# A change to a kernel

A Trainium2 kernel in raw Bass. Each change is traced through the code before it is run; then its result is given, and at the end why.

## The inputs

From the reference program:

~~~python
D_MODEL = 1024
BATCH = 1
SEQ = 2048
DEPTH = 1
D_MIX = D_MODEL
HG_HEADS = 4
HG_DK = 128
HG_DV = 128
HG_WIDTH = HG_HEADS * HG_DV
HG_CHUNK = 64
AT_HEADS = 8
AT_HEAD_DIM = 64
AT_WIDTH = AT_HEADS * AT_HEAD_DIM
DILATED_PATTERNS = ((128, 1), (512, 4), (2048, 16))
ATT_BLOCK = 128
ROPE_THETA = 10000.0
NORM_EPS = 1e-6
IN_SPLITS = (HG_HEADS * HG_DK, HG_HEADS * HG_DK, HG_WIDTH, HG_WIDTH,
             AT_WIDTH, AT_WIDTH, AT_WIDTH, AT_WIDTH)
IN_COLS = sum(IN_SPLITS)
kernel_name = "hgrn2_dilated_attn_parallel_hybrid"
_drawn_inputs = setup_inputs
def setup_inputs(seed: int = 0) -> dict:
    key = jax.random.key(seed)
    ks = jax.random.split(key, 8)
    x = jax.random.normal(ks[0], (BATCH, SEQ, D_MODEL), jnp.float32)
    norm_w = 1.0 + 0.02 * jax.random.normal(ks[1], (DEPTH, D_MODEL), jnp.float32)
    w_in = jax.random.normal(ks[2], (DEPTH, D_MODEL, IN_COLS), jnp.float32) * D_MODEL ** -0.5
    hgrn_lb_logits = 0.5 * jax.random.normal(ks[3], (DEPTH + 1, HG_HEADS * HG_DK), jnp.float32)
    hg_norm_w = 1.0 + 0.02 * jax.random.normal(ks[4], (DEPTH, HG_HEADS * HG_DV), jnp.float32)
    w_out = jax.random.normal(ks[5], (DEPTH, D_MIX, D_MODEL), jnp.float32) * D_MIX ** -0.5
    final_norm_w = 1.0 + 0.02 * jax.random.normal(ks[6], (D_MODEL,), jnp.float32)
    return {"x": x, "norm_w": norm_w, "w_in": w_in, "hgrn_lb_logits": hgrn_lb_logits,
            "hg_norm_w": hg_norm_w, "w_out": w_out, "final_norm_w": final_norm_w}
def setup_inputs(seed=0):
    import zlib
    import numpy as np
    out = dict(_drawn_inputs(seed))
    spreads = {}
    factors = {'norm_w': 4.613, 'hgrn_lb_logits': 2.71, 'hg_norm_w': 7.514, 'final_norm_w': 2.738}
    for name, (base, spread) in spreads.items():
        noise = np.random.default_rng([zlib.crc32(name.encode()), seed]).standard_normal(out[name].shape)
        drawn = base * np.exp(spread * noise) if base else spread * noise
        out[name] = __import__('jax').numpy.asarray(drawn.astype(out[name].dtype))
    for name, factor in factors.items():
        out[name] = (out[name] * factor).astype(out[name].dtype)
    return out
~~~

## The kernel

This version passes the check below. Parts that the changes do not touch are left out, as marked.

~~~python
import itertools
from contextlib import ExitStack
import numpy as np
import concourse.bass as bass
from concourse import mybir
F32 = mybir.dt.float32
F32R = mybir.dt.float32r
I32 = mybir.dt.int32
ALU = mybir.AluOpType
ACT = mybir.ActivationFunctionType
P = 128
SEQ, D = 2048, 1024
KT_N = D // P
TILES = SEQ // P
HG_UNITS, AT_UNITS = 4, 4
DENSE = HG_UNITS
AT_BLOCKS = AT_UNITS * 4
AT_TILES = AT_UNITS * 16
HG_PIECES = 4 * (2 * HG_UNITS + 3)
GC = 256
PIECES = 4
X_SLOTS = 4
Q_SLOTS = 3
NEAR_SLOTS = 3
FAR_SLOTS = 6
AT_SLOTS = 3
MX_SLOTS = 4
BLOCKS = 4
BT = SEQ // BLOCKS
CH = BT // P
HD = 64
EPS = 1e-6
PARTS = 8
# ... lines 34 to 51 stand in the diff
        if n + 1 < AT_BLOCKS:
            groups += [("A", n + 1), ("B", n + 1)]
        groups.append(("Z", n))
# ... lines 55 to 58 left out
    index = 3 * n + {"A": -1, "B": 0, "Z": 4}[kind]
# ... lines 60 to 65 left out
    runs, kk, many = [], 0, tile // CH % BLOCKS + 1
    while kk < many:
        run = min(many - kk, FAR_SLOTS - far_slot(tile, kk) % FAR_SLOTS)
# ... lines 69 to 72 left out
    return sum(len(far_runs(z)) for z in range(tile % 2, tile + 1, 2))
def build(nc, x, w_groups, w_units, w_out, norm_w, gate_g, lb_logits, final_w, rope, near_mask, far_mask, tri_masks, out):
    vg_dram = nc.dram_tensor("values_gates", (HG_UNITS, SEQ, GC), F32, kind="Internal").ap()
    v_dram = nc.dram_tensor("values", (2, SEQ, GC), F32, kind="Internal").ap()
    mixed_dram = nc.dram_tensor("mixed", (SEQ, D // 2), F32, kind="Internal").ap()
# ... lines 78 to 80 left out
    with ExitStack() as ctx:
# ... lines 82 to 84 left out
        def sem(name):
            return ctx.enter_context(nc.semaphore(name))
        bank = [ctx.enter_context(nc.psum_tensor(f"bank{i}", [P, 512], F32)) for i in range(8)]
        U_HI, U_LO, W_AT, STAGE, IDENT, SG, VG, ROOM_AT, NW = 0, 16384, 32768, 40960, 41984, 42112, 42368, 42880, 57040
        ROOM = NW - ROOM_AT
        u_hi = at("u_hi", U_HI, [KT_N, SEQ], F32R)
        u_lo = at("u_lo", U_LO, [KT_N, SEQ], F32R)
        w_hi = [at(f"w_hi{s}", W_AT + 4096 * s, [KT_N, GC], F32R) for s in range(2)]
        w_lo = [at(f"w_lo{s}", W_AT + 4096 * s + 2048, [KT_N, GC], F32R) for s in range(2)]
        stage = [at(f"stage{s}", STAGE + 512 * s, [2, GC]) for s in range(2)]
        ident = at("ident", IDENT, [P])
# ... lines 96 to 114 left out
        lb_all, omlb_all = r.take(HG_UNITS), r.take(HG_UNITS)
        lb, omlb = r.take(1), r.take(1)
        lb_in, lb_tmp = r.take(2, HG_UNITS), r.take(HG_UNITS)
        half_neg = r.take(16)
        g_all = r.take(HG_UNITS + 1, P)
        g_cur = r.take(P)
        qb, kb, fb, Ab, Rb, Vb = (r.take(BT) for _ in range(6))
        sgq, osq = r.take(BT), r.take(BT)
        base_k, base_q, lev8, lev16, lev32, lev64 = (r.take(BT) for _ in range(6))
        q_in = r.take(BT)
        st = r.take(CH, P)
        k_tok = r.take(CH, P)
        states = [r.take(CH, P) for _ in range(2)]
        tot = {h: r.take(BT // h) for h in (8, 16, 32, 64, 128)}
        vg_blk = [r.take(CH, GC) for _ in range(2)]
        ms_o, rs_o = r.take(CH), r.take(CH)
# ... lines 131 to 155 left out
        r1, _ = take("r1", [BT])
        t2, t2_at = take("t2", [BT])
        t3, _ = take("t3", [BT])
# ... lines 159 to 161 left out
        far_v, _ = take("far_v", [FAR_SLOTS, P])
        near_v, _ = take("near_v", [NEAR_SLOTS, P])
        p_far, _ = take("p_far", [2, BT])
        far_m, _ = take("far_m", [BT])
        gate, _ = take("gate", [BT])
# ... lines 167 to 170 left out
        w16, _ = take("w16", [2, 2, CH])
# ... lines 172 to 201 left out
        lo_done, vz_ready, sig_done = sem("lo_done"), sem("vz_ready"), sem("sig_done")
        gate_done, gated, vg_stored0 = sem("gate_done"), sem("gated"), sem("vg_stored0")
        vg_stored1, q_ready, f_ready = sem("vg_stored1"), sem("q_ready"), sem("f_ready")
        sq_done, f_read, q_read = sem("sq_done"), sem("f_read"), sem("q_read")
        fk_ready, lev_ready, lev_mm = sem("fk_ready"), sem("lev_ready"), sem("lev_mm")
        lev_read, kt_mm, kt_read = sem("lev_read"), sem("kt_mm"), sem("kt_read")
        u_mm, st_ready, o_mm = sem("u_mm"), sem("st_ready"), sem("o_mm")
        osq_done, rs_done, out_done0 = sem("osq_done"), sem("rs_done"), sem("out_done0")
# ... lines 210 to 215 stand in the diff
        z_done, roped, qk_hi = sem("z_done"), sem("roped"), sem("qk_hi")
# ... lines 217 to 239 left out
        vg_stored = [vg_stored0, vg_stored1]
        vg_loaded = [vg_loaded0, vg_loaded1]
        out_stored = [out_stored0, out_stored1]
        fill = filler_parts()
        AHEAD = 12
# ... lines 245 to 268 left out
        def vz_bank(t, beside):
            return {"prologue": (bank[7], bank[0]), "hgrn": (bank[7], bank[4]), "dense": (bank[1], bank[2])}[beside][t % 2]
# ... lines 271 to 276 left out
        def _(sp):
            def after(semaphore, value):
                sp.wait_ge(semaphore, value)
                if not isinstance(value, int):
                    sp.sem_inc(passed_sp, 1)
            def load_piece(n, i):
                if not (isinstance(n, int) and 4 * n + i < 2):
                    after(lo_done, n * 4 + (i - 1))
                sp.dma_start(stage[i % 2][:, :, :],
                             w_groups[bass.ds(n, 1), :, 2 * i:2 * i + 2, :].rearrange("a p k c -> (a p) k c"))\
                    .then_inc(w_landed[i % 2], 16)
            def phase1_store(U, t, values=False):
                if values:
                    after(sig_done, U * 16 + (t + 1))
                    sp.dma_start(v_dram[U - HG_UNITS, t * P:(t + 1) * P, :], vg_tile[t % 2][:, :]).then_inc(vg_stored[t % 2], 16)
                    return
                after(gated, U * 16 + (t + 1))
                sp.dma_start(vg_dram[bass.ds(U, 1), t * P:(t + 1) * P, :].rearrange("a t c -> (a t) c"),
                             vg_tile[t % 2][:, :]).then_inc(vg_stored[t % 2], 16)
# ... lines 296 to 310 left out
            load_piece(0, 3)
            sp.dma_start(tri, tri_masks).then_inc(tri_landed, 16)
# ... lines 313 to 357 stand in the diff
                sp.dma_start(xr[t % MX_SLOTS][:, :], x[t * P:(t + 1) * P, :]).then_inc(xr_landed[t % MX_SLOTS], 16)
            def load_attended(t):
                sp.dma_start(at_in[t % AT_SLOTS][:, :, :],
# ... lines 361 to 514 left out
            for t in range(TILES - MX_SLOTS, TILES):
                after(fin_done, t + 1)
                sp.dma_start(out[t * P:(t + 1) * P, :], hh[t % 2][:, :]).then_inc(fin_stored[t % 2], 16)
            after(fin_stored[0], TILES // 2 * 16)
# ... lines 519 to 542 stand in the diff
                pe.wait_ge(xn_done, t + 1)
# ... lines 544 to 551 left out
            for t in range(TILES):
# ... lines 553 to 617 stand in the diff
                if part == 0:
                    if kind == "A":
                        pe.wait_ge(lo_done, HG_PIECES - 4 if v == 0 else unit_pieces(v)[2])
# ... lines 621 to 673 left out
            out_fill = [(t, half, k) for t, half in ((0, 0), (0, 1), (1, 0)) for k in range(KT_N)]
            def between(T, first, many):
                if T <= AT_TILES - 4:
# ... lines 677 to 685 stand in the diff
                    pe.wait_ge(z_done, AT_BLOCKS - 1)
                elif t == 1:
# ... lines 688 to 695 left out
            pe.wait_ge(q_read, HG_UNITS * 4 + ONE)
            pe.wait_ge(sig_done, HG_UNITS * 16 + 16)
            for kind in "AB":
# ... lines 699 to 705 stand in the diff
                v, t = divmod(T, TILES)
# ... lines 707 to 766 left out
            def weigh(T):
                g = T // CH % BLOCKS
# ... lines 769 to 784 stand in the diff
            def values_landed(T):
# ... lines 786 to 839 left out
        def _(act):
            def split_hi(n, i, slot):
                act.wait_ge(w_landed[i % 2], n * 32 + 16 * (i // 2 + 1))
                nc.scalar.copy(w_hi[slot][:, 2 * i:2 * i + 2, :], stage[i % 2][:, :, :]).then_inc(hi_done, 1)
# ... lines 844 to 847 left out
            def phase1_tile(U, t, beside):
                vz = vz_bank(t, beside)
                act.wait_ge(vz_ready, U * 16 + (t + 1))
                if not (isinstance(U, int) and U == 0 and t < 2):
                    act.wait_ge(vg_stored[t % 2], U * 128 + 16 * (t // 2))
                if isinstance(U, int) and U >= HG_UNITS:
                    nc.scalar.copy(vg_tile[t % 2][:, :], vz[:, 0:GC]).then_inc(sig_done, 1)
# ... lines 855 to 864 stand in the diff
                    if step >= 1:
                        act.wait_ge(xsq_done, step)
                    nc.scalar.activation(xsq, xt[step % X_SLOTS], ACT.Square,
                                         accum_out=ss[:, step:step + 1]).then_inc(xsq_done, 1)
# ... lines 869 to 872 left out
                if step < 3:
                    for i in ((0,), (1, 2), (3,))[step]:
                        split_hi(0, i, 0)
                if step == 3:
                    act.wait_ge(lb_step, 2)
# ... lines 878 to 918 stand in the diff
                nc.scalar.copy(turned[0][:, 0, :], r1[:, :])
                nc.scalar.copy(turned[1][:, 0, :], t3[:, :]).then_inc(qk_hi, 1)
            act.wait_ge(vz_ready, (DENSE + 1) * 16)
# ... lines 922 to 924 left out
                phase1_tile(DENSE + 1, t, "dense")
# ... lines 926 to 1031 left out
        def _(pool):
            def split_lo(n, i, slot):
                pool.wait_ge(hi_done, n * 4 + (i + 1))
                nc.gpsimd.tensor_tensor(w_lo[slot][:, 2 * i:2 * i + 2, :], stage[i % 2][:, :, :],
                                        w_hi[slot][:, 2 * i:2 * i + 2, :].bitcast(F32), ALU.subtract)\
                    .then_inc(lo_done, 1)
# ... lines 1038 to 1041 left out
            def phase1_tile(U, t, beside):
                z = vg_tile[t % 2][:, P:GC]
                if not (isinstance(U, int) and U >= HG_UNITS):
                    pool.wait_ge(sig_done, U * 16 + (t + 1))
# ... lines 1046 to 1053 stand in the diff
            nc.gpsimd.affine_select(out=ident[:, :], in_=ident[:, :], compare_op=ALU.not_equal, fill=1.0,
                                    base=0, pattern=[[-1, P]], channel_multiplier=1).then_inc(const_ready, 1)
            own = 2
            for step in range(TILES + 4):
# ... lines 1058 to 1068 left out
                if step == 3:
                    pool.wait_ge(g_landed, 16)
                    nc.gpsimd.tensor_copy(g_cur, g_all[:, 0, :]).then_inc(pool_step, 1)
                    own += 1
# ... lines 1073 to 1110 stand in the diff
                return ap.rearrange("p (m c) -> p c m", c=CH)
            def keys_first(n, pieces):
                pool.wait_ge(lo_done, pieces)
# ... lines 1114 to 1178 left out
        def _(dve):
            count = [0]
            def tick(ins):
                count[0] += 1
                ins.then_inc(dve_step, 1)
                return count[0]
            def settle(upto=None):
                dve.wait_ge(dve_step, upto or count[0])
            def restart():
                settle()
                dve.sem_clear(dve_step)
                count[0] = 0
# ... lines 1191 to 1237 left out
            def halves(ap, h):
                v_ = ap.rearrange("p (n s h) -> p n s h", s=2, h=h)
                return v_[:, :, 0, :], v_[:, :, 1, :]
            def bc(t_ap, side, h):
# ... lines 1242 to 1250 stand in the diff
                    elif kind == "L":
                        dve.wait_ge(fk_ready, u * 4 + (b + 1 + ONE))
# ... lines 1253 to 1291 left out
                        for l, (h, lev) in enumerate(((8, lev8), (16, lev16), (32, lev32), (64, lev64))):
                            dve.wait_ge(lev_mm, u * 20 + (5 * b + l + 2))
# ... lines 1294 to 1306 stand in the diff
                            k_scaled = tick(tt(k0, k0, bc(tot[h], 1, h)))
                            settle(q_copied)
# ... lines 1309 to 1317 left out
                    elif kind == "M":
# ... lines 1319 to 1321 left out
                        for l in range(LEVELS):
# ... lines 1323 to 1330 left out
                            elif l < 3:
                                h = 4 << l
                                sel = tri[:, l:l + 1, 0:P // 2].to_broadcast([P, CH, P // 2])
                                into = st.rearrange("p c (n s h) -> p c n s h", s=2, h=h)[:, :, :, 1, :]
                                last = nc.vector.copy_predicated(into, sel.rearrange("p c (n h) -> p c n h", h=h),
# ... lines 1336 to 1342 stand in the diff
                        dve.wait_ge(u_mm, u * 4 + (b + 1 + ONE))
# ... lines 1344 to 1355 left out
                    elif kind == "Z":
                        dve.wait_ge(rs_done, u * 4 + (b + 1 + ONE))
                        for c in range(CH):
                            last = (nc.vector.scalar_tensor_tensor(
                                out=vg_blk[b % 2][:, c, P:GC], in0=bank[6][:, c * P:(c + 1) * P],
# ... lines 1361 to 1368 stand in the diff
                dve.wait_ge(a_ready, n + 1)
# ... lines 1370 to 1488 left out
                    nc.vector.scalar_tensor_tensor(out=gate_of(n), in0=gate_of(n), scalar=1.0, in1=bank[filler_bank("Z", n)][:, :],
                                                   op0=ALU.add, op1=ALU.mult).then_inc(z_done, 1)
# ... lines 1491 to 1527 left out
    half = HD // 2
# ... lines 1529 to 1536 left out
    step = qi + (CH - 1) * P - np.arange(BT)[None, :]
# ... lines 1538 to 1543 left out
        later = pairs.reshape(P, P // (2 * h), 2, h)[:, :, 1, :].reshape(P, P // 2)
# ... lines 1545 to 1553 left out
    for U in range(HG_UNITS):
# ... lines 1555 to 1586 left out
~~~

## The check

Each version is built for the chip and then run in the instruction-level simulator with its race detector on. The run must end, and the outputs must be finite and agree with the reference within bounds. A version can fail by a data race, a semaphore race, a deadlock, NaN or inf, wrong values, a read of memory that it has not written, or a refusal by the build. The simulator fills memory that was never written with NaN and refuses most reads of bytes that still belong to an earlier tile. The race detector takes semaphore waits and drains, with what follows from them, as order. Queue order serves between TensorE's matmuls and transposes, except in the row-tile case below; on another engine it does not order a compute instruction's write after an earlier compute instruction's read, whatever the distance. It also counts as data races, when nothing orders them, two engines on one PSUM bank and 32-partition quadrant, reads included; two matmuls from different row tiles of one tiling mode into one bank and quadrant; and two Pool instructions in which different Q7 cores both read or both write the same 16 partitions, the cores being counted from each operand's start partition. A wait on an engine's compute instruction covers its earlier compute instructions. Most reads of SBUF or PSUM bytes last written under another tensor's name are refused, padding included.

## Change 1, to the kernel above

~~~diff
--- before.py
+++ after.py
@@ -34,18 +34,43 @@
 LEVELS = 5
 MASKED = -1e30
 ONE = 1
-HG_STEPS = ([("P", 0), ("K", 0), ("L", 0), ("P", 1)] + [("T", t) for t in range(5)]
-            + [("M", 0), ("K", 1), ("L", 1), ("P", 2), ("O", 0), ("T", 5), ("T", 6)]
-            + [("M", 1), ("Z", 0), ("K", 2), ("L", 2), ("P", 3), ("O", 1), ("T", 7), ("T", 8)]
-            + [("M", 2), ("Z", 1), ("K", 3), ("L", 3), ("T", 9), ("O", 2)] + [("T", t) for t in range(10, 15)]
-            + [("M", 3), ("Z", 2), ("T", 15), ("O", 3), ("Z", 3)])
-SPLIT_AT = {"prologue": (1, 4, 7, 10), "hgrn": (8, 10, 11, 13)}
-def tiles_before(kind, b):
-    return sum(k == "T" for k, _ in HG_STEPS[:HG_STEPS.index((kind, b))])
-def odd_before(kind, b):
-    return tiles_before(kind, b) // 2 * 2
-def blocks_before(kind, tile):
-    return sum(k == kind for k, _ in HG_STEPS[:HG_STEPS.index(("T", tile))])
+HG_BLOCKS = HG_UNITS * BLOCKS
+HG_TILES = ((3, 3, 3, 3), (4, 4, 4, 4), (4, 4, 4, 4), (2, 2, 6, 6))
+SPLIT_AT = (1, 4, 7, 10)
+def hg_steps():
+    steps = [("N", 0, 0), ("G", 0, 0), ("G", 0, 1), ("P", 0, 0)] + [("V", 0, i) for i in range(2)]
+    steps += [("G", 0, 2), ("G", 0, 3), ("K", 0, 0), ("L", 0, 0), ("P", 0, 1)]
+    steps += [("V", 0, 2), ("V", 0, 3)] + [("T", 0, t) for t in range(4)]
+    for n in range(HG_BLOCKS):
+        u, b = divmod(n, BLOCKS)
+        tile = sum(HG_TILES[u][:b]) + (4 if u == 0 else 0)
+        tiles = [("T", u, tile + i) for i in range(HG_TILES[u][b])]
+        steps.append(("M", u, b))
+        if n + 1 < HG_BLOCKS:
+            steps += [("K", *divmod(n + 1, BLOCKS)), ("L", *divmod(n + 1, BLOCKS))]
+        if b == 0 and u > 0:
+            steps += [("V", u, 2), ("V", u, 3)]
+        if n + 2 < HG_BLOCKS:
+            steps.append(("P", *divmod(n + 2, BLOCKS)))
+        else:
+            steps += tiles[:2]
+            tiles = tiles[2:]
+        if b == 1:
+            steps += [("H", u, 0), ("H", u, 1)]
+        steps.append(("O", u, b))
+        if b == 1:
+            steps += [("W", u, 0), ("W", u, 1), tiles[0], ("H", u, 2), ("W", u, 2), tiles[1], ("H", u, 3), ("W", u, 3)]
+            tiles = tiles[2:]
+        if b == BLOCKS - 1 and u + 1 < HG_UNITS:
+            steps += [("G", u + 1, 0), ("G", u + 1, 1)] + tiles + [("N", u + 1, 0)]
+            steps += [("V", u + 1, 0), ("V", u + 1, 1), ("G", u + 1, 2), ("G", u + 1, 3)]
+        else:
+            steps += tiles
+        steps.append(("Z", u, b))
+    return steps
+HG_STEPS = hg_steps()
+def steps_before(kind, step):
+    return sum(k == kind for k, _, _ in HG_STEPS[:HG_STEPS.index(step)])
 def filler_parts():
     groups = []
     for n in range(AT_BLOCKS):
@@ -210,6 +235,7 @@
         out_done1, vg_loaded0, vg_loaded1 = sem("out_done1"), sem("vg_loaded0"), sem("vg_loaded1")
         out_stored0, out_stored1, cur_ready = sem("out_stored0"), sem("out_stored1"), sem("cur_ready")
         passed_sp, passed_dve, passed_pool = sem("passed_sp"), sem("passed_dve"), sem("passed_pool")
+        lb_cur = sem("lb_cur")
         rs_half, dve_step, pool_step = sem("rs_half"), sem("dve_step"), sem("pool_step")
         a_ready, b_ready, z_ready = sem("a_ready"), sem("b_ready"), sem("z_ready")
         a_read, b_read, th_done = sem("a_read"), sem("b_read"), sem("th_done")
@@ -313,45 +339,38 @@
             for step in range(TILES + 5):
                 if step >= 5:
                     phase1_store(0, step - 5)
-                if step - 3 in SPLIT_AT["prologue"]:
-                    load_piece(1, SPLIT_AT["prologue"].index(step - 3))
+                if step - 3 in SPLIT_AT:
+                    load_piece(1, SPLIT_AT.index(step - 3))
                 if step + X_SLOTS < TILES:
                     after(xn_done, step + 1)
                     load_x(step + X_SLOTS)
-            def hg_unit(u, last):
-                def load_vg(b):
-                    if b == 0:
-                        after(vg_stored[0], u * 128 + 128)
-                        after(vg_stored[1], u * 128 + 128)
-                    after(out_stored[b % 2], u * 32 + (16 * (b // 2) + ONE))
-                    src = vg_dram[bass.ds(u, 1), b * BT:(b + 1) * BT, :]
-                    sp.dma_start(vg_blk[b % 2], src.rearrange("a (c t) n -> (a t) c n", c=CH))\
-                        .then_inc(vg_loaded[b % 2], 16)
-                for kind, i in HG_STEPS:
-                    if kind == "P":
-                        if i == 0:
-                            load_piece(2 * u + 2, 0)
-                            load_piece(2 * u + 2, 1)
-                            load_vg(0)
-                            load_piece(2 * u + 2, 2)
-                            load_piece(2 * u + 2, 3)
-                            load_vg(1)
-                    elif kind == "Z":
-                        after((out_done0, out_done1)[i % 2], u * 2 + (i // 2 + 1 + ONE))
-                        dst = mixed_dram[i * BT:(i + 1) * BT, bass.ds(u * P, P)]
-                        sp.dma_start(dst.rearrange("(c t) n -> t c n", c=CH), vg_blk[i % 2][:, :, P:GC])\
-                            .then_inc(out_stored[i % 2], 16)
-                        if i < 2:
-                            load_vg(i + 2)
-                    elif kind == "T":
-                        if i in SPLIT_AT["hgrn"]:
-                            load_piece(2 * u + 3, SPLIT_AT["hgrn"].index(i))
-                        phase1_store(u + 1, i, last)
-                        if last and i == TILES - 1:
-                            load_piece(2 * DENSE + 2, 0)
-                            load_piece(2 * DENSE + 2, 1)
-            for u in range(HG_UNITS):
-                hg_unit(u, u == HG_UNITS - 1)
+            def load_vg(u, b):
+                for z in range(2):
+                    after(vg_stored[z], u * 128 + 32 * (b + 1))
+                after(out_stored[b % 2], u * 32 + (16 * (b // 2) + ONE))
+                sp.dma_start(vg_blk[b % 2], vg_dram[u, b * BT:(b + 1) * BT, :].rearrange("(c t) n -> t c n", c=CH))\
+                    .then_inc(vg_loaded[b % 2], 16)
+            for kind, u, i in HG_STEPS:
+                if kind == "N" and u == 0:
+                    load_vg(0, 0)
+                    load_vg(0, 1)
+                elif kind == "G":
+                    load_piece(2 * u + 2, i)
+                elif kind == "H":
+                    load_piece(2 * u + 3, i)
+                elif kind == "Z":
+                    after((out_done0, out_done1)[i % 2], u * 2 + (i // 2 + 1 + ONE))
+                    dst = mixed_dram[i * BT:(i + 1) * BT, u * P:(u + 1) * P]
+                    sp.dma_start(dst.rearrange("(c t) n -> t c n", c=CH), vg_blk[i % 2][:, :, P:GC])\
+                        .then_inc(out_stored[i % 2], 16)
+                    n = BLOCKS * u + i + 2
+                    if n < HG_BLOCKS:
+                        load_vg(*divmod(n, BLOCKS))
+                elif kind == "T":
+                    phase1_store(u + 1, i, u == HG_UNITS - 1)
+                    if u == HG_UNITS - 1 and i == TILES - 1:
+                        load_piece(2 * DENSE + 2, 0)
+                        load_piece(2 * DENSE + 2, 1)
             def load_mixed(t):
                 sp.dma_start(mx[t % MX_SLOTS][:, :], mixed_dram[t * P:(t + 1) * P, :]).then_inc(mx_landed[t % MX_SLOTS], 16)
             def load_residual(t):
@@ -519,24 +538,28 @@
             after(fin_stored[1], TILES // 2 * 16)
         @block.tensor
         def _(pe):
-            def split_matmuls(dst, lhs_hi, lhs_lo, rhs_hi, rhs_lo, tiles=range(KT_N)):
-                for k in tiles:
-                    nc.tensor.matmul(dst, lhs_hi(k), rhs_hi(k), start=(k == 0), stop=False)
-                    nc.tensor.matmul(dst, lhs_hi(k), rhs_lo(k), start=False, stop=False)
+            def split_matmuls(dst, lhs_hi, lhs_lo, rhs_hi, rhs_lo, done):
+                for k in range(KT_N):
+                    yield nc.tensor.matmul(dst, lhs_hi(k), rhs_hi(k), start=(k == 0), stop=False)
+                    yield nc.tensor.matmul(dst, lhs_hi(k), rhs_lo(k), start=False, stop=False)
                     last = nc.tensor.matmul(dst, lhs_lo(k), rhs_hi(k), start=False, stop=(k == KT_N - 1))
-                return last
+                    if k == KT_N - 1:
+                        last.then_inc(done, 1)
+                    yield last
+            def run(matmuls):
+                for _ in matmuls:
+                    pass
             def phase1_tile(U, t, beside):
                 if t == 0:
                     pe.wait_ge(lo_done, U * 8 + 4)
                 if t >= 2:
                     pe.wait_ge(sig_done, U * 16 + (t - 1))
                 if beside == "hgrn" and t % 2:
-                    pe.wait_ge(kt_read, U * 4 + (blocks_before("M", t) - BLOCKS + ONE))
+                    pe.wait_ge(kt_read, steps_before("M", ("T", U - 1, t)) + ONE)
                 sl = slice(t * P, (t + 1) * P)
-                last = split_matmuls(vz_bank(t, beside)[:, 0:GC],
-                                     lambda k: u_hi[:, k, sl], lambda k: u_lo[:, k, sl],
-                                     lambda k: w_hi[0][:, k, :], lambda k: w_lo[0][:, k, :])
-                last.then_inc(vz_ready, 1)
+                yield from split_matmuls(vz_bank(t, beside)[:, 0:GC],
+                                         lambda k: u_hi[:, k, sl], lambda k: u_lo[:, k, sl],
+                                         lambda k: w_hi[0][:, k, :], lambda k: w_lo[0][:, k, :], vz_ready)
             pe.wait_ge(const_ready, 16 + 1)
             pe.sem_inc(lev_mm, LEVELS)
             def x_transposes(t):
@@ -553,65 +576,86 @@
                 if t + 2 < TILES:
                     x_transposes(t + 2)
                 pe.wait_ge(ulo_done, t + 1)
-                phase1_tile(0, t, "prologue")
+                run(phase1_tile(0, t, "prologue"))
             level_ops = [(base_k, base_q), (lev8, lev8), (lev16, lev16), (lev32, lev32), (lev64, lev64)]
-            def hg_unit(u):
-                for kind, b in HG_STEPS:
-                    if kind == "P":
-                        if b == 0:
-                            pe.wait_ge(lo_done, u * 8 + 8)
-                            pe.wait_ge(sig_done, u * 16 + 16)
-                        sl = slice(b * BT, (b + 1) * BT)
-                        pe.wait_ge(q_read, u * 4 + (b + ONE))
-                        split_matmuls(bank[0][:, :], lambda k: w_hi[1][:, k, 0:P], lambda k: w_lo[1][:, k, 0:P],
-                                      lambda k: u_hi[:, k, sl], lambda k: u_lo[:, k, sl]).then_inc(q_ready, 1)
-                        pe.wait_ge(f_read, u * 4 + (b + ONE))
-                        last = split_matmuls(bank[1][:, :], lambda k: w_hi[1][:, k, P:GC], lambda k: w_lo[1][:, k, P:GC],
-                                             lambda k: u_hi[:, k, sl], lambda k: u_lo[:, k, sl])
-                        last.then_inc(f_ready, 1)
-                    elif kind == "M":
-                        pe.wait_ge(lev_ready, u * 4 + (b + 1 + ONE))
-                        pe.wait_ge(kt_read, u * 4 + (b + ONE))
-                        pe.wait_ge(sig_done, u * 16 + (16 + odd_before("M", b)))
-                        for c in range(CH):
-                            last = nc.tensor.transpose(bank[4][:, c * P:(c + 1) * P], kb[:, c * P:(c + 1) * P], ident[:, :])
-                        last.then_inc(kt_mm, 1)
-                        for l, (ka, qa) in enumerate(level_ops):
-                            pe.wait_ge(lev_read, u * (4 * LEVELS) + (b * LEVELS + l + 1))
-                            for c in range(CH):
-                                if 0 < l < LEVELS - 1:
-                                    later = qa[:, c * P:(c + 1) * P].rearrange("p (n s h) -> p n s h", s=2, h=4 << l)[:, :, 1, :]
-                                    last = nc.tensor.matmul(bank[2 + l % 2][:, c * P // 2:(c + 1) * P // 2],
-                                                            ka[:, c * P:(c + 1) * P], later, start=True, stop=True)
-                                elif l == 0:
-                                    last = nc.tensor.matmul(bank[2 + l % 2][:, c * P:(c + 1) * P], ka[:, c * P:(c + 1) * P],
-                                                            qa[:, c * P:(c + 1) * P], start=True, stop=True)
-                                else:
-                                    last = nc.tensor.matmul(bank[2 + l % 2][0:64, c * P + 64:(c + 1) * P],
-                                                            ka[:, c * P:c * P + 64], qa[:, c * P + 64:(c + 1) * P],
-                                                            start=True, stop=True)
-                            last.then_inc(lev_mm, 1)
-                        pe.wait_ge(kt_read, u * 4 + (b + 1 + ONE))
-                        pe.wait_ge(vg_loaded[b % 2], u * 32 + 16 * (b // 2 + 1))
-                        pe.wait_ge(st_ready, u * 4 + (b + ONE))
-                        for c in range(CH):
-                            last = nc.tensor.matmul(bank[5][:, c * P:(c + 1) * P], k_tok[:, c, :], vg_blk[b % 2][:, c, 0:P],
+            COMPACT = 3
+            def queries(u, b):
+                if b == 0:
+                    pe.wait_ge(lo_done, u * 8 + 8)
+                    if u == 0:
+                        pe.wait_ge(sig_done, TILES)
+                sl = slice(b * BT, (b + 1) * BT)
+                pe.wait_ge(q_read, u * 4 + (b + ONE))
+                yield from split_matmuls(bank[0][:, :], lambda k: w_hi[1][:, k, 0:P], lambda k: w_lo[1][:, k, 0:P],
+                                         lambda k: u_hi[:, k, sl], lambda k: u_lo[:, k, sl], q_ready)
+            def forgets(u, b):
+                sl = slice(b * BT, (b + 1) * BT)
+                pe.wait_ge(f_read, u * 4 + (b + ONE))
+                yield from split_matmuls(bank[1][:, :], lambda k: w_hi[1][:, k, P:GC], lambda k: w_lo[1][:, k, P:GC],
+                                         lambda k: u_hi[:, k, sl], lambda k: u_lo[:, k, sl], f_ready)
+            def scan_block(u, b, beside, many):
+                pe.wait_ge(lev_ready, u * 4 + (b + 1 + ONE))
+                pe.wait_ge(kt_read, u * 4 + (b + ONE))
+                pe.wait_ge(sig_done, TILES + steps_before("T", ("M", u, b)) // 2 * 2)
+                for c in range(CH):
+                    last = nc.tensor.transpose(bank[4][:, c * P:(c + 1) * P], kb[:, c * P:(c + 1) * P], ident[:, :])
+                last.then_inc(kt_mm, 1)
+                for l, (ka, qa) in enumerate(level_ops):
+                    pe.wait_ge(lev_read, u * (4 * LEVELS) + (b * LEVELS + l + 1))
+                    for c in range(CH):
+                        if l == COMPACT:
+                            last = nc.tensor.matmul(bank[2 + l % 2][0:64, c * 64:(c + 1) * 64], ka[:, c * P:c * P + 64],
+                                                    qa[:, c * P + 64:(c + 1) * P], start=True, stop=True)
+                        elif 0 < l < LEVELS - 1:
+                            later = qa[:, c * P:(c + 1) * P].rearrange("p (n s h) -> p n s h", s=2, h=4 << l)[:, :, 1, :]
+                            last = nc.tensor.matmul(bank[2 + l % 2][:, c * P // 2:(c + 1) * P // 2],
+                                                    ka[:, c * P:(c + 1) * P], later, start=True, stop=True)
+                        elif l == 0:
+                            last = nc.tensor.matmul(bank[2 + l % 2][:, c * P:(c + 1) * P], ka[:, c * P:(c + 1) * P],
+                                                    qa[:, c * P:(c + 1) * P], start=True, stop=True)
+                        else:
+                            last = nc.tensor.matmul(bank[2 + l % 2][0:64, c * P + 64:(c + 1) * P],
+                                                    ka[:, c * P:c * P + 64], qa[:, c * P + 64:(c + 1) * P],
                                                     start=True, stop=True)
-                        last.then_inc(u_mm, 1)
-                    elif kind == "O":
-                        pe.wait_ge(st_ready, u * 4 + (b + 1 + ONE))
-                        pe.wait_ge(out_done0, u * 2 + (b + 1) // 2 + ONE)
-                        pe.wait_ge(out_done1, u * 2 + (b // 2 + ONE))
-                        for c in range(CH):
-                            nc.tensor.matmul(bank[6][:, c * P:(c + 1) * P], st[:, c, :], vg_blk[b % 2][:, c, 0:P],
-                                             start=True, stop=False)
-                            last = nc.tensor.matmul(bank[6][:, c * P:(c + 1) * P], q_in[:, c * P:(c + 1) * P],
-                                                    states[b % 2][:, c, :], start=False, stop=True)
-                        last.then_inc(o_mm, 1)
-                    elif kind == "T":
-                        phase1_tile(u + 1, b, "hgrn")
-            for u in range(HG_UNITS):
-                hg_unit(u)
+                    last.then_inc(lev_mm, 1)
+                    run(itertools.islice(beside, many))
+                pe.wait_ge(kt_read, u * 4 + (b + 1 + ONE))
+                pe.wait_ge(vg_loaded[b % 2], u * 32 + 16 * (b // 2 + 1))
+                pe.wait_ge(st_ready, u * 4 + (b + ONE))
+                for c in range(CH):
+                    last = nc.tensor.matmul(bank[5][:, c * P:(c + 1) * P], k_tok[:, c, :], vg_blk[b % 2][:, c, 0:P],
+                                            start=True, stop=True)
+                last.then_inc(u_mm, 1)
+                run(beside)
+            def read_out(u, b):
+                pe.wait_ge(st_ready, u * 4 + (b + 1 + ONE))
+                pe.wait_ge(out_done0, u * 2 + (b + 1) // 2 + ONE)
+                pe.wait_ge(out_done1, u * 2 + (b // 2 + ONE))
+                for c in range(CH):
+                    nc.tensor.matmul(bank[6][:, c * P:(c + 1) * P], st[:, c, :], vg_blk[b % 2][:, c, 0:P],
+                                     start=True, stop=False)
+                    last = nc.tensor.matmul(bank[6][:, c * P:(c + 1) * P], q_in[:, c * P:(c + 1) * P],
+                                            states[b % 2][:, c, :], start=False, stop=True)
+                last.then_inc(o_mm, 1)
+            def value_tile(u, t):
+                yield from phase1_tile(u + 1, t, "hgrn")
+            started = set()
+            for at_, (kind, u, b) in enumerate(HG_STEPS):
+                if kind == "P":
+                    if (u, b) not in started:
+                        run(queries(u, b))
+                    run(forgets(u, b))
+                elif kind == "M":
+                    after_it = next((k, v, z) for k, v, z in HG_STEPS[at_ + 1:] if k in "PT")
+                    started.add(after_it[1:])
+                    if after_it[0] == "P":
+                        scan_block(u, b, queries(*after_it[1:]), 3)
+                    else:
+                        scan_block(u, b, value_tile(*after_it[1:]), 5)
+                elif kind == "O":
+                    read_out(u, b)
+                elif kind == "T" and (u, b) not in started:
+                    run(value_tile(u, b))
             def filler_matmuls(kind, n, part):
                 v, b = divmod(n, BLOCKS)
                 bk = bank[filler_bank(kind, n)]
@@ -677,9 +721,6 @@
                     return itertools.chain.from_iterable(filler_matmuls(*f) for f in fillers(T, first, many))
                 at_ = 6 * (T - (AT_TILES - 3)) + first - 2
                 return itertools.chain.from_iterable(output_matmuls(*f) for f in out_fill[max(at_, 0):at_ + many])
-            def run(matmuls):
-                for _ in matmuls:
-                    pass
             def mixed_transposes(t):
                 pe.wait_ge(mx_landed[t % MX_SLOTS], 16 * (t // MX_SLOTS + 1))
                 if t == 0:
@@ -699,7 +740,7 @@
                 for part in range(PARTS):
                     filler(kind, 0, part)
             for t in range(TILES):
-                phase1_tile(DENSE + 1, t, "dense")
+                run(phase1_tile(DENSE + 1, t, "dense"))
             for kind, n, part in fill[0:AHEAD]:
                 filler(kind, n, part)
             def key_tiles(h, T):
@@ -769,16 +810,16 @@
                 lo = 1 if T % TILES == 0 else 0
                 near_o, far_o = 2 * P * (T % 2), 2 * P * (T % 2) + P
                 pe.wait_ge(pt_near_far1, 2 * T + 1)
-                for h in range(2):
-                    hs = slice(HD * h, HD * h + HD)
-                    for kk in range(lo, 2):
+                for kk in range(lo, 2):
+                    for h in range(2):
+                        hs = slice(HD * h, HD * h + HD)
                         nc.tensor.matmul(bank[6][hs, near_o:near_o + P], near_v[:, (T - 1 + kk) % NEAR_SLOTS, hs], pT[0][:, 2 * h + kk, :],
                                          start=(kk == lo), stop=(kk == 1))
                 pe.wait_ge(pt_far0, T + 1)
                 pe.wait_ge(pt_near_far1, 2 * T + 2)
-                for h in range(2):
-                    hs = slice(HD * h, HD * h + HD)
-                    for kk in range(g + 1):
+                for kk in range(g + 1):
+                    for h in range(2):
+                        hs = slice(HD * h, HD * h + HD)
                         last = nc.tensor.matmul(bank[6][hs, far_o:far_o + P], far_v[:, far_slot(T, kk) % FAR_SLOTS, hs], pT[1 + h][:, kk, :],
                                                 start=(kk == 0), stop=(kk == g))
                 last.then_inc(pv_mm, 1)
@@ -855,10 +896,8 @@
                 else:
                     nc.scalar.copy(vg_tile[t % 2][:, :], vz[:, 0:GC])
                     nc.scalar.activation(sg_tile[t % 2][:, :], vz[:, P:GC], ACT.Sigmoid).then_inc(sig_done, 1)
-                if t in SPLIT_AT.get(beside, ()):
-                    if beside == "hgrn":
-                        act.wait_ge(f_ready, U * 4)
-                    split_hi(2 * U + 1, SPLIT_AT[beside].index(t), 1)
+                if beside == "prologue" and t in SPLIT_AT:
+                    split_hi(1, SPLIT_AT.index(t), 1)
             for step in range(TILES + 4):
                 if step < TILES:
                     act.wait_ge(x_landed[step % X_SLOTS], 16 * (step // X_SLOTS + 1))
@@ -878,41 +917,39 @@
                     nc.scalar.activation(lb_in, lb_in, ACT.Exp).then_inc(lb_step, 1)
                 if step >= 4:
                     phase1_tile(0, step - 4, "prologue")
-            def hg_unit(u):
-                for kind, b in HG_STEPS:
-                    if kind == "P":
-                        if b == 0:
-                            act.wait_ge(vz_ready, u * 16 + 16)
-                            for i in (0, 1):
-                                split_hi(2 * u + 2, i, 0)
-                        act.wait_ge(q_ready, u * 4 + (b + 1))
-                        act.wait_ge(q_read, u * 4 + (b + ONE))
-                        nc.scalar.activation(sgq, bank[0][:, :], ACT.Sigmoid).then_inc(sq_done, 1)
-                        if b == 0:
-                            for i in (2, 3):
-                                split_hi(2 * u + 2, i, 0)
-                    elif kind == "K":
-                        act.wait_ge(f_ready, u * 4 + (b + 1))
-                        act.wait_ge(lev_ready, u * 4 + (b + ONE))
-                        act.wait_ge(kt_mm, u * 4 + (b + ONE))
-                        nc.scalar.activation(fb, bank[1][:, :], ACT.Sigmoid)
-                        nc.scalar.activation(kb, bank[1][:, :], ACT.Sigmoid, scale=-1.0).then_inc(f_read, 1)
-                    elif kind == "M":
-                        act.wait_ge(kt_mm, u * 4 + (b + 1 + ONE))
-                        act.wait_ge(u_mm, u * 4 + (b + ONE))
-                        nc.scalar.copy(k_tok.rearrange("p c k -> p (c k)"), bank[4][:, :]).then_inc(kt_read, 1)
-                    elif kind == "O":
-                        act.wait_ge(o_mm, u * 4 + (b + 1 + ONE))
-                        act.wait_ge(osq_done, u * 4 + (b + ONE))
-                        act.wait_ge(rs_done, u * 4 + (b + ONE))
-                        for c in range(CH):
-                            last = nc.scalar.activation(osq[:, c * P:(c + 1) * P], bank[6][:, c * P:(c + 1) * P],
-                                                        ACT.Square, accum_out=ms_o[:, c:c + 1])
-                        last.then_inc(osq_done, 1)
-                    elif kind == "T":
-                        phase1_tile(u + 1, b, "hgrn")
-            for u in range(HG_UNITS):
-                hg_unit(u)
+            for kind, u, b in HG_STEPS:
+                if kind == "V":
+                    if b == 0:
+                        act.wait_ge(vz_ready, u * 16 + 16)
+                    split_hi(2 * u + 2, b, 0)
+                elif kind == "W":
+                    if b == 0:
+                        act.wait_ge(f_ready, u * 4 + 4)
+                    split_hi(2 * u + 3, b, 1)
+                elif kind == "P":
+                    act.wait_ge(q_ready, u * 4 + (b + 1))
+                    act.wait_ge(q_read, u * 4 + (b + ONE))
+                    nc.scalar.activation(sgq, bank[0][:, :], ACT.Sigmoid).then_inc(sq_done, 1)
+                elif kind == "K":
+                    act.wait_ge(f_ready, u * 4 + (b + 1))
+                    act.wait_ge(lev_ready, u * 4 + (b + ONE))
+                    act.wait_ge(kt_mm, u * 4 + (b + ONE))
+                    nc.scalar.activation(fb, bank[1][:, :], ACT.Sigmoid)
+                    nc.scalar.activation(kb, bank[1][:, :], ACT.Sigmoid, scale=-1.0).then_inc(f_read, 1)
+                elif kind == "M":
+                    act.wait_ge(kt_mm, u * 4 + (b + 1 + ONE))
+                    act.wait_ge(u_mm, u * 4 + (b + ONE))
+                    nc.scalar.copy(k_tok.rearrange("p c k -> p (c k)"), bank[4][:, :]).then_inc(kt_read, 1)
+                elif kind == "O":
+                    act.wait_ge(o_mm, u * 4 + (b + 1 + ONE))
+                    act.wait_ge(osq_done, u * 4 + (b + ONE))
+                    act.wait_ge(rs_done, u * 4 + (b + ONE))
+                    for c in range(CH):
+                        last = nc.scalar.activation(osq[:, c * P:(c + 1) * P], bank[6][:, c * P:(c + 1) * P],
+                                                    ACT.Square, accum_out=ms_o[:, c:c + 1])
+                    last.then_inc(osq_done, 1)
+                elif kind == "T":
+                    phase1_tile(u + 1, b, "hgrn")
             def queries_keys_hi(n):
                 act.wait_ge(roped, n + 1)
                 act.wait_ge(k_second, n + 1)
@@ -1046,8 +1083,8 @@
                     nc.gpsimd.tensor_tensor(z, z, sg_tile[t % 2][:, :], ALU.mult).then_inc(gate_done, 1)
                     pool.wait_ge(gate_done, U * 16 + (t + 1))
                     nc.gpsimd.tensor_tensor(z, z, g_cur, ALU.mult).then_inc(gated, 1)
-                if t in SPLIT_AT[beside]:
-                    split_lo(2 * U + 1, SPLIT_AT[beside].index(t), 1)
+                if beside == "prologue" and t in SPLIT_AT:
+                    split_lo(1, SPLIT_AT.index(t), 1)
             nc.gpsimd.memset(ident[:, :], 0.0).then_inc(pool_step, 1)
             nc.gpsimd.memset(half_neg, -0.5).then_inc(pool_step, 1)
             pool.wait_ge(pool_step, 2)
@@ -1073,38 +1110,37 @@
                 if step >= 4:
                     phase1_tile(0, step - 4, "prologue")
             pool.wait_ge(lb_ready, 1)
-            def hg_unit(u):
-                for kind, b in HG_STEPS:
-                    if kind == "P":
-                        if b == 0:
-                            pool.wait_ge(fk_ready, u * 4 + ONE)
-                            pool.wait_ge(gated, u * 16 + 16)
-                            nc.gpsimd.tensor_copy(lb, lb_all[:, bass.ds(u, 1)])
-                            nc.gpsimd.tensor_copy(omlb, omlb_all[:, bass.ds(u, 1)])
-                            nc.gpsimd.tensor_copy(g_cur, g_all[:, bass.ds(u + 1, 1), :].rearrange("p a b -> p (a b)"))\
-                                .then_inc(cur_ready, 1)
-                            pool.wait_ge(cur_ready, u + 1)
-                            for i in range(PIECES):
-                                split_lo(2 * u + 2, i, 0)
-                    elif kind == "K":
-                        pool.wait_ge(f_read, u * 4 + (b + 1 + ONE))
-                        pool.sem_inc(passed_pool, 1)
-                        nc.gpsimd.tensor_scalar(fb, fb, omlb[:, 0:1], lb[:, 0:1], ALU.mult, ALU.add)
-                        nc.gpsimd.tensor_scalar(kb, kb, omlb[:, 0:1], None, ALU.mult).then_inc(fk_ready, 1)
-                    elif kind == "O":
-                        pool.wait_ge(osq_done, u * 4 + (b + 1 + ONE))
-                        if b % 2 == 0:
-                            pool.wait_ge(out_done1, u * 2 + (b // 2 + ONE))
-                        else:
-                            pool.wait_ge(out_done0, u * 2 + (b + 1) // 2 + ONE)
-                        pool.sem_inc(passed_pool, 1)
-                        nc.gpsimd.tensor_scalar(rs_o, ms_o, 1.0 / P, EPS, ALU.mult, ALU.add).then_inc(rs_half, 1)
-                        pool.wait_ge(rs_half, u * 4 + (b + 1))
-                        nc.gpsimd.tensor_tensor(rs_o, rs_o, half_neg[:, 0:CH], ALU.pow).then_inc(rs_done, 1)
-                    elif kind == "T":
-                        phase1_tile(u + 1, b, "hgrn")
-            for u in range(HG_UNITS):
-                hg_unit(u)
+            for kind, u, b in HG_STEPS:
+                if kind == "N":
+                    pool.wait_ge(gated, u * 16 + 16)
+                    nc.gpsimd.tensor_copy(g_cur, g_all[:, u + 1, :]).then_inc(cur_ready, 1)
+                    pool.wait_ge(cur_ready, u + 1)
+                elif kind == "V":
+                    split_lo(2 * u + 2, b, 0)
+                elif kind == "W":
+                    split_lo(2 * u + 3, b, 1)
+                elif kind == "K":
+                    if b == 0:
+                        pool.wait_ge(fk_ready, u * 4 + ONE)
+                        nc.gpsimd.tensor_copy(lb, lb_all[:, u:u + 1])
+                        nc.gpsimd.tensor_copy(omlb, omlb_all[:, u:u + 1]).then_inc(lb_cur, 1)
+                        pool.wait_ge(lb_cur, u + 1)
+                    pool.wait_ge(f_read, u * 4 + (b + 1 + ONE))
+                    pool.sem_inc(passed_pool, 1)
+                    nc.gpsimd.tensor_scalar(fb, fb, omlb[:, 0:1], lb[:, 0:1], ALU.mult, ALU.add)
+                    nc.gpsimd.tensor_scalar(kb, kb, omlb[:, 0:1], None, ALU.mult).then_inc(fk_ready, 1)
+                elif kind == "O":
+                    pool.wait_ge(osq_done, u * 4 + (b + 1 + ONE))
+                    if b % 2 == 0:
+                        pool.wait_ge(out_done1, u * 2 + (b // 2 + ONE))
+                    else:
+                        pool.wait_ge(out_done0, u * 2 + (b + 1) // 2 + ONE)
+                    pool.sem_inc(passed_pool, 1)
+                    nc.gpsimd.tensor_scalar(rs_o, ms_o, 1.0 / P, EPS, ALU.mult, ALU.add).then_inc(rs_half, 1)
+                    pool.wait_ge(rs_half, u * 4 + (b + 1))
+                    nc.gpsimd.tensor_tensor(rs_o, rs_o, half_neg[:, 0:CH], ALU.pow).then_inc(rs_done, 1)
+                elif kind == "T":
+                    phase1_tile(u + 1, b, "hgrn")
             for i in range(4):
                 split_lo(2 * DENSE + 2, i, 0)
             def classes(ap):
@@ -1242,9 +1278,11 @@
                 v_ = t_ap.rearrange("p (n s) -> p n s", s=2)[:, :, side]
                 return v_[:, :, None].to_broadcast([P, v_.shape[1], h])
             restart()
-            def hg_unit(u):
-                for kind, b in HG_STEPS:
-                    if kind == "P":
+            def hg_part():
+                for kind, u, b in HG_STEPS:
+                    if kind == "N" and u > 0:
+                        restart()
+                    elif kind == "P":
                         dve.wait_ge(sq_done, u * 4 + (b + 1))
                         settle()
                         tt(qb, bank[0][:, :], sgq).then_inc(q_read, 1)
@@ -1294,13 +1332,17 @@
                             if l == 0:
                                 settle()
                                 k_scaled = q_scaled = count[0]
-                            l0, l1 = halves(lev, h)
+                            if h == 32:
+                                l0, l1 = (lev.rearrange("p (c s n h) -> p c s n h", s=2, n=2, h=h)[:, :, z] for z in range(2))
+                            else:
+                                l0, l1 = halves(lev, h)
                             q0, q1 = halves(qb, h)
                             k0, k1 = halves(kb, h)
                             settle(k_scaled)
-                            k_copied = tick(nc.vector.tensor_copy(l0, k0))
+                            to_copy = [z.rearrange("p (c n) h -> p c n h", n=2) if h == 32 else z for z in (k0, q1)]
+                            k_copied = tick(nc.vector.tensor_copy(l0, to_copy[0]))
                             settle(q_scaled)
-                            q_copied = tick(nc.vector.tensor_copy(l1, q1))
+                            q_copied = tick(nc.vector.tensor_copy(l1, to_copy[1]))
                             pair = tot[h].rearrange("p (n s) -> p n s", s=2)
                             tick(tt(tot[2 * h], pair[:, :, 0], pair[:, :, 1]))
                             settle(k_copied)
@@ -1336,7 +1378,7 @@
                                                                  half.rearrange("p c (n h) -> p c n h", h=h))
                             elif l == 3:
                                 tick(nc.vector.tensor_copy(st[0:32, :, 32:64], half[0:32, :, 0:32]))
-                                last = nc.vector.tensor_copy(st[64:96, :, 96:128], half[64:96, :, 32:64])
+                                last = nc.vector.tensor_copy(st[64:96, :, 96:128], half[32:64, :, 32:64])
                             else:
                                 last = nc.vector.tensor_copy(st[0:64, :, 64:128], src[0:64, :, 64:128])
                             last.then_inc(lev_read, 1)
@@ -1361,8 +1403,7 @@
                                 scalar=rs_o[:, c:c + 1], in1=vg_blk[b % 2][:, c, P:GC], op0=ALU.mult, op1=ALU.mult))
                         last.then_inc((out_done0, out_done1)[b % 2], 1)
                 restart()
-            for u in range(HG_UNITS):
-                hg_unit(u)
+            hg_part()
             def classes(ap):
                 return ap.rearrange("p (m c) -> p c m", c=CH)
             def rope_a(n):
~~~

### Trace

1. Hunks in order.
 - Header: `HG_STEPS` becomes one global list of (kind, unit, index). `HG_TILES` is new, and `SPLIT_AT` is prologue only.
 - Semaphores: `lb_cur` is new.
 - SP: `load_vg`, piece loads on G/H, stores on Z/T.
 - PE: `split_matmuls` is a generator. `queries`, `forgets`, `scan_block`, `read_out` and `value_tile` are new; queries or a value tile interleave with level matmuls. Level 3 is compacted to bank 3 rows 0:64.
 - `weigh`: the kk and h loops swap in bank 6.
 - ACT: V/W splits, no dynamic unit.
 - Pool: N writes `g_cur`; K at b==0 writes `lb`, `omlb`.
 - DVE: `restart()` on N for u>0, the `lev32` layout, and a copy from `half[32:64]`.

2. Schedule by hand. Start: N, G0, G1, P(0,0), V0, V1, G2, G3, K, L, P(0,1), V2, V3, T0..T3. n=0: M, K(0,1), L(0,1), P(0,2), O, T4..T6, Z. Unit 0 has 4+12=16 tiles, units 1 and 2 have 4·4=16, and unit 3 has 2+2+6+6=16. n=14: M, K, L, T4, T5, O, T6..T9, Z. n=15: M, T10, T11, O, T12..T15, Z. Every tile appears once.

3. Weight pieces: can SP, ACT and Pool wait on each other? `load_piece` needs `lo_done >= 4n+i-1`, meaning all pieces up to two back. G(0,0) needs 7, and the prologue supplies 8. G(0,2) needs 9, which is V(0,0). H(0,0) needs 11, after V(0,2). H(0,2) needs 13, after W(0,0). W(0,0) precedes T0 of that block on Pool, so SP's store of that tile does not block it. G(1,0) needs 15, after W(0,2). G(1,2) needs 17, after V(1,0), which waits `vz_ready` 32; PE's 32nd tile, T(0,15), comes earlier in the list. `load_piece(10, 0)` needs 39, and W(3,2) gives it. No cycle.

4. Slot reuse. V(u,0) waits `vz_ready, u * 16 + 16`, so no tile still reads `w_hi[0]`. W(u,0) waits `f_ready, u * 4 + 4`; P(u,3) is placed at n=4u+1 before W, so slot 1 is free. `queries(u+1,0)` waits `lo_done` 8u+16 beside M(u,2): groups 0..2u+3 make 8u+16, and W(u,3) lies earlier. T(u,0) waits 8u+12, given by V(u,3). Closed both ways.

5. Values and gates. `load_vg` waits `vg_stored[z]` at 128u+32(b+1). A block has four tiles, two per parity, 32 each, so the count covers exactly its rows. At Z(0,2), load_vg(1,0) needs tiles 0..3 of unit 1; SP has stored 13. At Z(2,3), load_vg(3,1) is equally late. The `out_stored` wait protects `vg_blk`. For values, `phase1_store(4, ...)` goes to `v_dram`.

6. Bank 7 and bank 4 handover. The old sig_done wait of each unit's first P is now only for u==0. T(u,0) skips its own wait; what protects bank 7? M(u,0) waits `TILES + steps_before("T", ...) // 2 * 2`: u=1 gives 16+16=32, all unit-1 tiles copied. M(0,0) gives 20, including odd tiles 1 and 3 in bank 4. Where the count is odd (11 before M(0,3)) the unwaited tile is even, in bank 7. Odd tiles wait `kt_read` for every M before them, plus ONE. Bank 0's prologue use is closed by `sig_done, TILES` at u==0.

7. Interleaving. Beside M(n), n≤13, the next P/T is P(n+2), in bank 0, while the scan uses 2, 3, 4 and 5. Beside M(3,2) it is T4 and beside M(3,3) T10, both even, so bank 7 and never bank 4. Five level slots take 15 or 24 of the 24 matmuls, and `run(beside)` finishes the rest. The open accumulation group is not cleared, since `first_mm` clears only its own bank and quadrants per the Trainium skill's PSUM page. `q_read` for n+2 needs DVE's P(n+1), which precedes DVE's M(n). ACT's P(n+2) follows its M(n) copy, which PE needs, so no loop. T4 waits sig_done 67, tile 2 copied; T10 waits 73, tile 8 copied. Both are earlier on ACT.

8. Unit boundary. K(u+1,0) waits on kt_mm and lev_ready are linear in 4u+b, so the boundary behaves like an interior block. O(u+1,0) waits out_done1 at 2(u+1)+1, i.e. Z(u,3). Z(u,3) precedes M(u+1,0) on DVE.

9. Pool scalars. K(u,0) waits `fk_ready, u * 4 + ONE` before overwriting `lb`; the previous readers are complete. `lb_cur` then orders both copies before use. N(u) waits `gated` 16u+16 and writes `g_all[:, u+1, :]`; index 4 is within five rows, and unit U=u+1 reads the right gate.

10. DVE restart. At N(u+1) `restart()` settles and then clears, so no increment is outstanding. It now falls between L(u+1,0) and M(u+1,0). Would a tick saved in L be awaited in M? The printed L ticks `k_scaled`, `q_scaled`, `k_copied` and `q_copied` are used inside L. The M body and the state initialisation at b==0 are largely left out; a write to `states` placed in L would meet O(u,3), but no printed line shows one.

11. Compact level. For h=32, `lev` is (c s n h) = 4·2·2·32 = 512. `l0` and the reshaped `k0` are both [P,4,2,32]; likewise `l1` and `q1`. Columns c·128..+63 hold both key halves, +64..+127 both query halves. The product is 64×64 at c·64: rows 0:32 × cols 0:32 is n=0, rows 32:64 × cols 32:64 is n=1. DVE puts them at `st[0:32, :, 32:64]` and `st[64:96, :, 96:128]`, keys 64..95 and queries 96..127, correct. `half[32:64]` is written by the new matmul (M=64). Input starts at quadrant 1 and output at quadrant 2, one PSUM input and one SBUF output, so the two-SBUF-input hang rule does not apply. PE's rewrite of bank 3 waits lev_read.

12. `weigh`. Head 0 writes partitions 0..63, head 1 writes 64..127. Their start flags clear different quadrants, so interleaving h keeps both sums. The near group ends before far starts in the same quadrants. Contraction stays 128 rows, so there are no different row tiles. The final matmul is still h=1, kk=g; TensorE matmuls complete in order, so `pv_mm` covers all.

13. Weighing: no printed line yields a fault. The riskiest new access is `half[32:64, :, 32:64]`, closed by the matmul into `bank[2 + l % 2][0:64, c * 64:(c + 1) * 64]` and its lev_mm wait. The remaining risk is in the unprinted DVE state code at the unit boundary. The forecast is that the version passes.

Verdict before the run: it passes the check (chance of passing: 80 in 100).

### Result

The version deadlocked.

~~~text
DeadlockException: Deadlock detected!
simulate(): machine quiescent with 13 timeline(s) still parked — deadlock:
  Core 0: ACT waits for PE, PE waits for ACT.
  Core 0: ACT is stuck at I-10688 (EventSemaphore, just before kernel.py:897): vz_ready (Sem119) is 32 and must be >= 33. PE I-2956 (Matmult, kernel.py:545) would add 1, but comes 24 instructions after I-2932, where PE is stuck; 53 more instructions would add to it.
  Core 0: PE is stuck at I-2932 (EventSemaphore, just before kernel.py:543): sig_done (Sem120) is 32 and must be >= 34. ACT I-10690 (Activation, kernel.py:898) would add 1, but comes 2 instructions after I-10688, where ACT is stuck; 63 more instructions would add to it.
  Core 0: SP is stuck at I
~~~

## Trying a fix

ACT waits at `phase1_tile(2, 0)` for `vz_ready` 33. PE stands before the first matmul of `phase1_tile(2, 3)`, waiting for `sig_done` 34; the SP entry is cut. So PE skipped U=2 tiles 0, 1 and 2. `started.add(after_it[1:])` stores only unit and index. P(1,0), P(1,1) and P(1,2), begun beside M(0,2), M(0,3) and M(1,0), thus suppress T(1,0), T(1,1) and T(1,2); P(1,3) is recorded only after T(1,3). Three, three and four tiles drop in units 1 to 3, leaving 54 of 64 increments: the message's one plus 53. ACT keeps all 64. The repair must keep P and T entries apart: in the recorded key and both membership tests. Loosening the waits would leave the values uncomputed.

~~~diff
--- before.py
+++ after.py
@@ -643,10 +643,10 @@
             for at_, (kind, u, b) in enumerate(HG_STEPS):
                 if kind == "P":
-                    if (u, b) not in started:
+                    if (kind, u, b) not in started:
                         run(queries(u, b))
                     run(forgets(u, b))
                 elif kind == "M":
                     after_it = next((k, v, z) for k, v, z in HG_STEPS[at_ + 1:] if k in "PT")
-                    started.add(after_it[1:])
+                    started.add(after_it)
                     if after_it[0] == "P":
                         scan_block(u, b, queries(*after_it[1:]), 3)
@@ -655,5 +655,5 @@
                 elif kind == "O":
                     read_out(u, b)
-                elif kind == "T" and (u, b) not in started:
+                elif kind == "T" and (kind, u, b) not in started:
                     run(value_tile(u, b))
             def filler_matmuls(kind, n, part):
~~~

Full keys skip only the queries and the two value tiles, T(3,4) and T(3,10), already issued beside a scan, so `vz_ready` regains all its increments and tile order matches ACT. T(1,0) needs `lo_done` 20, which V(1,3) supplies earlier. The later units now run for the first time: unit 3's interleaved tiles and left-out DVE lines across `restart()` could hide a second fault, but the printed counts close, so passing is likelier. Chance of passing: 85 in 100.

The patched version passed the check.

The pass confirms the key collision as the cause of the deadlock and shows no second fault in this check; the patched version was not run on a chip. The patch cures the fault: the tiles that PE dropped are issued again. It adds no wait and gives up no interleaving. All three uses of `started` are mended, and the printed code shows no other such set.

## Why change 1 failed

The rule comes from the code: a step may be skipped only if that same step was issued earlier, and every increment that a wait counts must be issued. Before the change PE walked `HG_STEPS` with no skip set and issued every T step. The missing increments are absent from the instruction stream itself, so a chip would hang as well (not run); the Trainium skill's page on debugging hangs lists unsatisfiable semaphore waits as a usual cause.

The trace in hindsight. Step 2 ends "Every tile appears once". That holds for `HG_STEPS`, but it was taken to hold for what PE emits. Step 7 followed the generators beside each M without opening `started.add(after_it[1:])` or its two tests, and no other step did. Listing the set at T(1,0), namely (0,2), (0,3), (1,0), (1,1), (1,2), shows the skip before any run. Unit 0 hides it, because T(0,2) and T(0,3) come before `M(0,0)`.

Step 6 counts 11 tiles before `M(0,3)`; the count is 4+9 = 13. The last tile is still even, so that conclusion stands.

Step 9 says N "writes `g_all[:, u+1, :]`"; it reads that slice and writes `g_cur`.

Steps 4, 5 and 7 counted, in the later units, on tiles that PE did not issue, the wait of T(u,0) in step 4 among them; their counts hold for the patched version. Step 13's "no printed line yields a fault" is false, since the key and the T test are printed in the diff, and the forecast built on it was wrong.

To carry over. Where a change starts work early and skips it later through a set of keys, list the set's contents at the first skipped candidate of each kind. Then compare what the issuing engine emits with what the waiting engines expect, in the second unit as well as the first.
